# A change to a kernel

A Trainium2 kernel in raw Bass. Each change is traced through the code before it is run; then its result is given, and at the end why.

## The inputs

From the reference program:

~~~python
D_MODEL = 1024
BATCH = 1
SEQ = 512
DEPTH = 1
D_MIX = D_MODEL
D_A = D_MIX // 2
D_B = D_MIX - D_A
HEAD_A = 64
G_A = D_A // HEAD_A
HEAD_B = 64
H_B = D_B // HEAD_B
CHUNK = 128
DECAY_RANK = 64
ICLR_RANK = 64
LN_EPS = 1e-5
GN_EPS = 64e-5
ALPHA = (2 * DEPTH) ** 0.25
BETA = (8 * DEPTH) ** -0.25
N_COLS_A = 3 * D_A
N_COLS_B = 4 * D_B + DECAY_RANK + ICLR_RANK
N_COLS = N_COLS_A + N_COLS_B
DEPTH_2 = 2
CTX_LEN = 256
GRID_W = 64
N_MIXERS = 3
E_BRANCH = 2 * D_MODEL
MLA_HEADS = D_MODEL // 64
MLA_NOPE = 128
MLA_ROPE = 64
MLA_V = 128
MLA_WIDTH = MLA_HEADS * MLA_V
MLA_Q_RANK = D_MODEL // 4
MLA_KV_RANK = D_MODEL // 8
MLA_SPLITS = (MLA_Q_RANK, MLA_Q_RANK + MLA_KV_RANK, MLA_Q_RANK + MLA_KV_RANK + MLA_ROPE)
MLA_IN = MLA_Q_RANK + MLA_KV_RANK + MLA_ROPE + MLA_WIDTH
ROPE_BASE = 10000.0
Q_BLOCK = 128
S5_GROUP = 16
S5_GROUPS = E_BRANCH // S5_GROUP
S5_STATE = 64
S5_CHUNK = 128
DT_MIN = 0.001
DT_MAX = 0.1
CONV_WIDTH = 31
CONV_PAD = CONV_WIDTH // 2
def setup_inputs(seed=0):
    out = dict(first_inputs(seed))
    for name, value in second_inputs(seed + 1).items():
        if name != "x":
            out[name + "_2"] = value
    return out
def setup_inputs(seed=0):
    import zlib
    import numpy as np
    out = dict(_drawn_inputs(seed))
    spreads = {}
    factors = {'b_ada': 3.985,
     'ln_v_g': 8.0,
     'ln_v_b': 8.0,
     'b_spatial': 3.405,
     'w_up': 3.04,
     'k_k': 5.125,
     'k_a': 3.3,
     'gn_g': 7.695,
     'gn_b': 8.0,
     'ln_b': 2.761,
     'c_2': 2.767,
     'ctx_2': 8.0,
     'c_ctx_2': 8.0,
     'b_mod_2': 8.0,
     'mla_w_in_2': 2.946,
     'mla_q_norm_2': 8.0,
     'mla_kv_norm_2': 8.0,
     'mla_w_uq_2': 8.0,
     'mla_w_uk_2': 8.0,
     'mla_w_uv_2': 3.115,
     'mla_w_out_2': 3.155,
     's5_w_in_2': 4.412,
     's5_lam_re_2': 64.0,
     's5_lam_im_2': 64.0,
     's5_log_dt_2': 64.0,
     's5_b_re_2': 64.0,
     's5_b_im_2': 64.0,
     's5_c_re_2': 64.0,
     's5_c_im_2': 64.0,
     's5_d_2': 4.871,
     's5_w_glu_2': 4.421,
     's5_b_glu_2': 51.104,
     's5_w_out_2': 4.358}
    for name, (base, spread) in spreads.items():
        noise = np.random.default_rng([zlib.crc32(name.encode()), seed]).standard_normal(out[name].shape)
        drawn = base * np.exp(spread * noise) if base else spread * noise
        out[name] = __import__('jax').numpy.asarray(drawn.astype(out[name].dtype))
    for name, factor in factors.items():
        out[name] = (out[name] * factor).astype(out[name].dtype)
    return out
~~~

## The kernel

This version passes the check below. Parts that the changes do not touch are left out, as marked.

~~~python
import math
from contextlib import ExitStack
import numpy as np
import concourse.bass as bass
from concourse import mybir
ALU = mybir.AluOpType
ACT = mybir.ActivationFunctionType
AX = mybir.AxisListType
F32 = mybir.dt.float32
F32R = mybir.dt.float32r
P = 128
BANK = 512
D = 1024
KD = D // P
# ... lines 15 to 24 left out
W_IN_TILES = 29
IN_ORDER = [*range(4, 8), *range(0, 4), *range(8, W_IN_TILES)]
# ... lines 27 to 40 left out
SLOT = KD * P
RING = 6
MASKS = ["ident", "ones", "block_ones", "dup", "diag2_lower", "diag2_upper", "incl_upper",
         "strict_upper", "level1", "level2", "level3", "level4", "level5"]
TABLES = {"reset": T, "rope": T}
COLUMNS = [
    ("c", KD), ("b_ada", 3 * KD), ("mu_b", 17), ("w0", NPAIR), ("a0", NPAIR), ("k_k", NPAIR),
# ... lines 48 to 56 left out
def constants():
    r = np.arange(P)
    row, col = r[:, None], r[None, :]
    same = lambda n: row // n == col // n
    masks = {
        "ident": row == col,
        "ones": np.ones((P, P)),
        "block_ones": same(64),
        "dup": row % 64 == col % 64,
        "diag2_lower": same(2) & (col < row),
        "diag2_upper": same(2) & (row < col),
        "incl_upper": same(CHUNK) & (row <= col),
        "strict_upper": same(CHUNK) & (row < col),
    }
    for level in range(1, LEVELS + 1):
        n = 2 ** level
        masks[f"level{level}"] = same(2 * n) & (row // n < col // n)
    out = {k: np.asarray(masks[k], np.float32) for k in MASKS}
    out["reset"] = np.tile((np.arange(T) % CHUNK != 0).astype(np.float32), (P, 1))
    pos = np.arange(T, dtype=np.float32)
    inv = (np.float32(10000.0) ** (-np.arange(16, dtype=np.float32) / np.float32(16))).astype(np.float32)
    ang_r = np.floor(pos / 64)[:, None] * inv
    ang_c = (pos % 64)[:, None] * inv
    ang = np.concatenate([ang_r, ang_r, ang_c, ang_c], axis=-1).astype(np.float32)
    sign = np.repeat(np.array([-1, 1, -1, 1], np.float32), 16)
    out["rope"] = np.concatenate([np.cos(ang).T, (np.sin(ang) * sign).T]).astype(np.float32)
    return np.ascontiguousarray(np.concatenate([out[k] for k in MASKS + list(TABLES)], axis=1))
N_CONST = len(MASKS) * P + sum(TABLES.values())
def weight_stream():
    s = [("w_ada", i, SLOT, ("ada", i)) for i in range(3 * KD)]
    s += [("w_in", i, SLOT, ("in", i)) for i in IN_ORDER]
    s += [("w_mod_0", i, SLOT, ("mod0", i)) for i in range(3 * KD)]
    s += [("w_mod_1", i, SLOT, ("mod1", i)) for i in range(3 * KD)]
    s += [("w_out", i, SLOT, ("out", i)) for i in range(KD)]
    s += [("mla_in", i, SLOT, ("mla_in", i)) for i in range(4)]
    s += [("mla_in", i, SLOT, ("mla_in", i)) for i in range(4, 20)]
    s += [("mla_head", i, 768, ("head", i)) for i in range(HEADS)]
    s += [("mla_out", i, SLOT, ("mla_out", i)) for i in range(2 * KD)]
    s += [("s5_in", i, SLOT, ("s5_in", i)) for i in range(2 * KE)]
    s += [("s5_glu", j, SLOT, ("glu", j)) for i in range(KE) for j in (2 * i, 2 * i + 1, 2 * KE + 2 * i, 2 * KE + 2 * i + 1)]
    s += [("s5_out", i, SLOT, ("s5_out", i)) for i in range(2 * KD)]
    return s
class Count:
    def __init__(self, semaphore, table):
        self.semaphore, self.table, self.value = semaphore, table, 0
    def mark(self, *step):
        self.table[step] = (self.semaphore, self.value)
    def up(self, *step):
        self.value += 1
        if step:
            self.mark(*step)
        return self.value
def build(nc, io, known):
    stream = weight_stream()
    slot_of = {key: n for n, (_, _, _, key) in enumerate(stream)}
    memory = ExitStack()
    with memory:
        psum = memory.enter_context(nc.psum_tensor("psum", [P, 8, BANK], F32))
        pe_done = memory.enter_context(nc.semaphore("pe_done"))
        act_done = memory.enter_context(nc.semaphore("act_done"))
        dve_done = memory.enter_context(nc.semaphore("dve_done"))
# ... lines 118 to 120 left out
        pe_count, act_count = Count("pe", steps), Count("act", steps)
        dve_count, pool_count = Count("dve", steps), Count("pool", steps)
        def at(*step):
            who, count = known.get(step, ("pe", 1))
            return done[who], count
# ... lines 126 to 135 left out
        def sb(stack, name, shape):
            return stack.enter_context(nc.sbuf_tensor(name, [P] + shape, F32))
        ring = sb(memory, "ring", [RING, SLOT])
# ... lines 139 to 143 left out
        ada = misc[:, 0:3 * KD]
        mods = [misc[:, (3 + 6 * i) * KD:(9 + 6 * i) * KD].rearrange("p (i v) -> p i v", v=2) for i in range(2)]
        vec2 = misc[:, 15 * KD:17 * KD].rearrange("p (i v) -> p i v", v=2)
        silu_c = misc[:, 17 * KD:18 * KD].unsqueeze(2)
        def mask(name):
            n = MASKS.index(name)
            return const[:, n * P:(n + 1) * P]
        reset = const[:, len(MASKS) * P:len(MASKS) * P + T]
        rope = const[:, len(MASKS) * P + T:len(MASKS) * P + 2 * T]
        def col(name, i=None):
            a, n = COLUMN_AT[name]
            return cols[:, a:a + n] if i is None else cols[:, a + i:a + i + 1]
        def slot(key):
            return ring[:, slot_of[key] % RING, :]
        def tile_w(key, k, width=P):
            return slot(key)[:, k * width:(k + 1) * width]
        def need_slot(e, key):
            n = slot_of[key]
            e.wait_ge(slot_loaded[n % RING], 16 * (n // RING + 1))
        def bank(n, a=0, b=BANK):
            return psum[:, n, a:b]
        def flat(a, b):
            return psum[:, :, :].rearrange("p b n -> p (b n)")[:, a:b]
# ... lines 167 to 174 left out
        def mod2_place(n, j):
            return psum[0:2, 7 - n % 2 - j // 4, (j % 4) * P:(j % 4 + 1) * P]
        def mod2_pe(pe, n, a, b):
            layer, batch = mod_batch(n)
            for j in range(a, b):
                key = (f"mod{layer}", batch[j])
                need_slot(pe, key)
                for k in range(KD):
                    ins = nc.tensor.matmul(mod2_place(n, j), vec2[:, k, :], tile_w(key, k), start=(k == 0), stop=(k == KD - 1))
                ins.then_inc(pe_done, 1)
                pe_count.up("free", slot_of[key])
                pe_count.mark("mod2", n, "row", j)
        def mod2_rows_dve(dve, n):
            for a, b in ((0, 4), (4, MOD_BATCH)):
                dve.wait_ge(*at("mod2", n, "row", MOD_BATCH - 1))
                nc.vector.tensor_copy(mod_row[0:2, n % 2, a * P:b * P],
                                      psum[0:2, 7 - n % 2 - a // 4, 0:(b - a) * P]).then_inc(dve_done, 1)
                dve.wait_ge(dve_done, dve_count.up("mod2", n, "rows"))
        def mod2_turn_pe(pe, n, b):
            pe.wait_ge(*at("mod2", n, "rows"))
            for j in range(MOD_BATCH):
                ins = nc.tensor.matmul(bank(b, 2 * j, 2 * j + 2), mod_row[0:2, n % 2, j * P:(j + 1) * P],
                                       mask("ident")[0:2, 0:2], start=True, stop=True)
            ins.then_inc(pe_done, 1)
            pe_count.up("mod2", n, "turned")
        def mod2_dve(dve, n, bank_no):
            layer, batch = mod_batch(n)
            a, b = batch[0], batch[-1] + 1
            dve.wait_ge(*at("mod2", n, "turned"))
            nc.vector.tensor_tensor(mods[layer][:, a:b, :], bank(bank_no, 0, 2 * MOD_BATCH).rearrange("p (i v) -> p i v", v=2),
                                    along(col(f"b_mod_{layer}")[:, a:b], 2), ALU.add).then_inc(dve_done, 1)
            dve.wait_ge(dve_done, dve_count.up("mod2", n, "added"))
            if b == 3 * KD:
                nc.vector.tensor_scalar(mods[layer][:, KD:2 * KD, :], mods[layer][:, KD:2 * KD, :], 1.0, None,
                                        ALU.add).then_inc(dve_done, 1)
                dve.wait_ge(dve_done, dve_count.up("mod2", n, "added"))
        def layer_norm_cm(name, z, tokens, sq, stat, gain, shift, eps_col, outs):
            parts = [(flat(5 * BANK, 5 * BANK + T), 0, T)]
            if tokens > T:
                parts = [(flat(5 * BANK - CTX, 5 * BANK), 0, CTX), (flat(5 * BANK, 5 * BANK + T), CTX, T)]
            sums = flat(5 * BANK + T - tokens, 5 * BANK + T)
            def pe_part(pe):
                for what, src in (("mean", z), ("var", sq)):
                    for k in range(KD):
                        pe.wait_ge(*at(name, "z" if what == "mean" else "sq", k))
                        for o, a, n in parts:
                            ins = nc.tensor.matmul(o, mask("ones"), src[:, k, a:a + n],
                                                   start=(k == 0), stop=(k == KD - 1))
                    ins.then_inc(pe_done, 1)
                    pe_count.up(name, what)
# ... lines 225 to 251 left out
        def phase_end(engine, count, phase):
            count.mark("end", phase, count.semaphore)
# ... lines 254 to 256 left out
        HALF_SLOT = SLOT // 2
# ... lines 258 to 260 left out
        def split_weights(name, buffers, keys):
# ... lines 262 to 272 left out
            def dve_part(dve, u):
# ... lines 274 to 276 left out
                if u % 2 == 1:
                    dve_count.mark("free", slot_of[keys[u // 2]])
            def pool_part(pool, u):
# ... lines 280 to 282 left out
                if u % 2 == 1:
                    pool_count.mark("free", slot_of[keys[u // 2]])
# ... lines 285 to 303 left out
                                    ALU.subtract).then_inc(dve_done, 1)
            dve.wait_ge(dve_done, dve_count.up(name, "rest", k))
        def start_dve(dve):
            for i, v in enumerate((LN_EPS, GN_EPS, NORM_EPS, 1e-12)):
                nc.vector.memset(eps[:, i:i + 1], v).then_inc(dve_done, 1)
                dve.wait_ge(dve_done, dve_count.up())
            dve.wait_ge(small_loaded, 32)
            dve_count.mark("eps")
        first = ExitStack()
        hT = sb(first, "hT", [KD, T])
        ada_row = hT[:, 0:6, :].rearrange("p k t -> p (k t)")
        def ada_act(act):
            act.wait_ge(small_loaded, 32)
            nc.scalar.activation(silu_c[:, :, 0], col("c"), ACT.Silu).then_inc(act_done, 1)
            act.wait_ge(act_done, act_count.up())
            for i, name in enumerate(("c_ctx_2", "c_2")):
                nc.scalar.activation(vec2[:, :, i], col(name), ACT.Silu).then_inc(act_done, 1)
                act.wait_ge(act_done, act_count.up("vectors"))
        def ada_pe(pe):
            pe.wait_ge(*at("vectors"))
            for i in range(3 * KD):
                need_slot(pe, ("ada", i))
                for k in range(KD):
                    ins = nc.tensor.matmul(psum[0:1, i // 4, (i % 4) * P:(i % 4 + 1) * P], silu_c[:, k, :],
                                           tile_w(("ada", i), k), start=(k == 0), stop=(k == KD - 1))
                ins.then_inc(pe_done, 1)
                pe_count.up("free", slot_of[("ada", i)])
                pe_count.mark("ada", "sum", i)
            for n in range(6):
                pe.wait_ge(*at("ada", "row", n))
                for i in range(4 * n, 4 * n + 4):
                    ins = nc.tensor.matmul(bank(7, i, i + 1), ada_row[0:1, i * P:(i + 1) * P], mask("ones")[0:1, 0:1],
                                           start=True, stop=True)
            ins.then_inc(pe_done, 1)
            pe_count.up("ada", "turned")
        def ada_dve(dve):
            for n in range(6):
                dve.wait_ge(*at("ada", "sum", 4 * n + 3))
                nc.vector.tensor_copy(ada_row[0:1, n * BANK:(n + 1) * BANK], psum[0:1, n, :]).then_inc(dve_done, 1)
                dve.wait_ge(dve_done, dve_count.up("ada", "row", n))
            dve.wait_ge(*at("ada", "turned"))
            nc.vector.tensor_tensor(ada, bank(7, 0, 3 * KD), col("b_ada"), ALU.add).then_inc(dve_done, 1)
            dve.wait_ge(dve_done, dve_count.up())
            nc.vector.tensor_scalar(ada[:, KD:2 * KD], ada[:, KD:2 * KD], 1.0, None, ALU.add).then_inc(dve_done, 1)
            dve.wait_ge(dve_done, dve_count.up())
            dve.wait_ge(x_loaded, 16)
            for k in range(KD):
                nc.vector.tensor_scalar(hT[:, k, :], xT[:, k, :], ada[:, KD + k:KD + k + 1],
                                        ada[:, k:k + 1], ALU.mult, ALU.add).then_inc(dve_done, 1)
                dve.wait_ge(dve_done, dve_count.up("hT", k))
        rkvg = sb(first, "rkvg", [16, T])
        wdad = sb(first, "wdad", [T])
# ... lines 356 to 369 left out
        mixT = hT
        def h_split_act(act):
            for k in range(KD):
                act.wait_ge(*at("hT", k))
                split_act(act, "h_split", h_split, hT, k)
        def h_split_dve(dve):
            for k in range(KD):
                split_dve(dve, "h_split", h_split, hT, k)
        def project_pe(pe):
            values = split_values(h_split)
            for job, m in enumerate(IN_ORDER):
                b = 1 + job % 5
                if job >= 5:
                    pe.wait_ge(*at("in", "evac", job - 5))
                if job < 4:
                    need_slot(pe, ("in", m))
                    for tt in range(TT):
                        for k in range(KD):
                            pe.wait_ge(*at("hT", k))
                            ins = nc.tensor.matmul(bank(b, tt * P, (tt + 1) * P), hT[:, k, tt * P:(tt + 1) * P],
                                                   tile_w(("in", m), k), start=(k == 0), stop=(k == KD - 1))
                    ins.then_inc(pe_done, 1)
                    pe_count.up("in", "mm", job)
                    pe_count.mark("free", slot_of[("in", m)])
# ... lines 394 to 398 left out
                pe_count.mark("in", "mm", job)
        def project_pool(pool):
            for u in range(2 * (W_IN_TILES - 4)):
                in_w_pool(pool, u)
        def project_dve(dve):
# ... lines 404 to 407 left out
            for i in range(17):
# ... lines 409 to 413 left out
                nc.vector.scalar_tensor_tensor(out=dst, in0=diff[:, :], scalar=col("mu_b", i),
                                               in1=prev[:, i % 2, 1:T + 1], op0=ALU.mult, op1=ALU.add).then_inc(dve_done, 1)
                dve.wait_ge(dve_done, dve_count.up("shifted", i))
        def gmlp_norm(dve):
# ... lines 418 to 420 left out
            nc.vector.tensor_reduce(vstat[:, 0, :], v3, AX.X, ALU.add).then_inc(dve_done, 1)
# ... lines 422 to 428 left out
            nc.vector.tensor_reduce(vstat[:, 2, :], s3, AX.X, ALU.add).then_inc(dve_done, 1)
# ... lines 430 to 438 left out
            nc.vector.tensor_tensor(vT[:, :, :], vT[:, :, :], over(lnv[:, 1, :], TT), ALU.add).then_inc(dve_done, 1)
# ... lines 440 to 445 left out
        def project_act(act):
            for job in range(W_IN_TILES + 1):
                if 4 <= job < W_IN_TILES:
# ... lines 449 to 454 left out
        def project_one(act, job, m):
            b = 1 + job % 5
            act.wait_ge(*at("in", "mm", job))
            if m < 4:
                nc.scalar.activation(uT[:, m, :], bank(b), ACT.Gelu_apprx_tanh).then_inc(act_done, 1)
                act.wait_ge(act_done, act_count.up("in", "evac", job))
            elif m < 8:
# ... lines 462 to 464 left out
                act.wait_ge(act_done, act_count.up("in", "evac", job))
                if m == 7:
                    act_count.mark("v_gelu")
            elif m < 12:
                nc.scalar.activation(gT[:, m - 8, :], bank(b), ACT.Silu).then_inc(act_done, 1)
                act.wait_ge(act_done, act_count.up("in", "evac", job))
                act_count.mark("silu_g", m - 8)
            else:
# ... lines 473 to 478 left out
                act.wait_ge(act_done, act_count.up("in", "evac", job))
                act_count.mark("raw", i)
# ... lines 481 to 486 left out
        def mixing_pe(pe):
            pe.wait_ge(*at("w_sp"))
            pe.wait_ge(*at("v_norm"))
            for q in range(4):
                if q < 2:
                    pe.wait_ge(*at("in", "evac", W_IN_TILES - 1))
                else:
                    pe.wait_ge(*at("mixed", q - 2))
                for e in range(2):
                    g = 2 * q + e
                    for tt in range(TT):
                        ins = nc.tensor.matmul(psum[64 * e:64 * e + 64, 6 + q % 2, tt * P:(tt + 1) * P],
# ... lines 499 to 502 left out
        def mixing_dve(dve):
            dve.wait_ge(*at("in", "mm", W_IN_TILES - 1))
            for q in range(4):
                dve.wait_ge(*at("mixing", q))
                m3 = mixT[:, q, :].rearrange("p (t c) -> p t c", t=TT)
                nc.vector.tensor_tensor(m3, bank(6 + q % 2).rearrange("p (t c) -> p t c", t=TT),
                                        over(b_sp[:, q, :], TT), ALU.add).then_inc(dve_done, 1)
# ... lines 510 to 518 left out
        up = sb(rw, "up", [D_B])
# ... lines 520 to 545 left out
        def rwkv_start_dve(dve):
            nc.vector.tensor_scalar(kscale[:, 0, :], col("k_a"), -1.0, 1.0, ALU.mult, ALU.add).then_inc(dve_done, 1)
# ... lines 548 to 555 left out
        def rwkv_prep_pe(pe, q):
# ... lines 557 to 572 left out
            nc.tensor.matmul(bank(2), mask("block_ones"), tmp[:, :], start=True, stop=True).then_inc(pe_done, 1)
# ... lines 574 to 576 left out
            nc.tensor.matmul(bank(3), mask("block_ones"), tmp[:, :], start=True, stop=True).then_inc(pe_done, 1)
# ... lines 578 to 580 left out
            for tt in range(TT):
# ... lines 582 to 586 left out
                for n, src in enumerate((a_cm[:, ts], be_cm[:, ts], ke_cm[:, ts], rkvg[:, 8 + q, ts])):
                    ins = nc.tensor.transpose(bank(4 + tt, n * P, (n + 1) * P), src, mask("ident"))
                ins.then_inc(pe_done, 1)
                pe_count.up("rw", q, "turned", tt)
        def rwkv_prep_act(act, q):
# ... lines 592 to 594 left out
            nc.scalar.activation(a_cm[:, :], bank(0), ACT.Sigmoid, bias=col("w0", q)).then_inc(act_done, 1)
            act.wait_ge(act_done, act_count.up("rw", q, "decay_sig"))
            act.wait_ge(*at("rw", q, "a_raw"))
            nc.scalar.activation(b_rate[:, :], bank(1), ACT.Sigmoid, bias=col("a0", q)).then_inc(act_done, 1)
# ... lines 599 to 611 left out
            for tt in range(TT):
                act.wait_ge(*at("rw", q, "turned", tt))
# ... lines 614 to 616 left out
        def rwkv_prep_dve(dve, q):
# ... lines 618 to 624 left out
            v.tensor_tensor_scan(g_cm[:, :], reset, a_cm[:, :], 0.0, ALU.mult, ALU.add).then_inc(dve_done, 1)
# ... lines 626 to 633 left out
            v.tensor_scalar(k_new[:, :], k_, col("k_k", q), None, ALU.mult).then_inc(dve_done, 1)
# ... lines 635 to 643 left out
            v.tensor_scalar(k_new[:, :], b_rate[:, :], col("k_a", q), kscale[:, 0, q:q + 1], ALU.mult, ALU.add).then_inc(dve_done, 1)
# ... lines 645 to 798 left out
        def rwkv_unit_pool(pool, q):
            for level in range(1, LEVELS + 1):
                for e in range(2):
# ... lines 802 to 806 left out
                    nc.gpsimd.tensor_tensor(unit["AL", e][:, level % 2, :, :], unit["AT", e][:, :, :],
                                            over(mask(f"level{level}"), TT), ALU.mult).then_inc(pool_done, 1)
                    pool.wait_ge(pool_done, pool_count.up("rw", q, ("AL", level), e))
        def rwkv_unit_dve(dve, q):
            v = nc.vector
            for e in range(2):
# ... lines 813 to 815 left out
                v.tensor_tensor(Z[:, :, :], tt4(bank(b)), over(mask("diag2_lower"), TT), ALU.mult).then_inc(dve_done, 1)
                dve.wait_ge(dve_done, dve_count.up())
                v.tensor_tensor(Z[:, :, :], Z[:, :, :], over(mask("ident"), TT), ALU.add).then_inc(dve_done, 1)
# ... lines 819 to 821 left out
                v.tensor_tensor(ZT[:, :, :], unit["AT", e][:, :, :], over(mask("diag2_upper"), TT), ALU.mult).then_inc(dve_done, 1)
                dve.wait_ge(dve_done, dve_count.up())
                v.tensor_tensor(ZT[:, :, :], ZT[:, :, :], over(mask("ident"), TT), ALU.add).then_inc(dve_done, 1)
# ... lines 825 to 838 left out
            for level in range(1, LEVELS + 1):
                for e in range(2):
# ... lines 841 to 843 left out
                    if level < LEVELS:
                        v.tensor_tensor(Z[:, :, :], tt4(bank(b + 2)), Z[:, :, :], ALU.add).then_inc(dve_done, 1)
                        dve.wait_ge(dve_done, dve_count.up("rw", q, ("Z", level), e))
                    v.tensor_tensor(ZT[:, :, :], tt4(bank(b + 3)), ZT[:, :, :], ALU.add).then_inc(dve_done, 1)
                    dve.wait_ge(dve_done, dve_count.up("rw", q, ("ZT", level), e))
            dve.wait_ge(*at("rw", q, "r_read", 1))
            v.tensor_tensor(r_read[:, :], bank(2), rkvg[:, q, :], ALU.add).then_inc(dve_done, 1)
# ... lines 851 to 853 left out
            for c in range(NCHUNK):
                src = bank(4 * (c % 2), (c // 2) * HEAD, (c // 2 + 1) * HEAD)
                for e in range(2):
                    v.scalar_tensor_tensor(out=carry[half(e), c, half(e)], in0=mask("ident")[half(e), half(e)],
                                           scalar=ends[half(e), c, CHUNK - 1:CHUNK], in1=src[half(e), :],
                                           op0=ALU.mult, op1=ALU.add).then_inc(dve_done, 1)
# ... lines 860 to 864 left out
            for c in range(NCHUNK - 1):
                dve.wait_ge(*at("rw", q, "state_mm", c))
                for e in range(2):
                    v.tensor_tensor(states[half(e), c + 1, half(e)], bank(7, c * HEAD, (c + 1) * HEAD)[half(e), :],
                                    inject[half(e), c, :], ALU.add).then_inc(dve_done, 1)
# ... lines 870 to 872 left out
        def group_norm_pe(pe):
            mod2_turn_pe(pe, 2 * NPAIR - 1, 4)
            for q in range(NPAIR):
                pe.wait_ge(*at("rw", q, "y_copied"))
                nc.tensor.matmul(bank(2 * (q % 2)), mask("block_ones"), rkvg[:, q, :], start=True, stop=True).then_inc(pe_done, 1)
                pe_count.up("gn", q, "sum")
                pe.wait_ge(*at("gn", q, "sq"))
                nc.tensor.matmul(bank(2 * (q % 2) + 1), mask("block_ones"), tmp[:, :], start=True, stop=True).then_inc(pe_done, 1)
                pe_count.up("gn", q, "ss")
        def group_norm_act(act):
# ... lines 883 to 886 left out
            for q in range(NPAIR):
                nc.scalar.activation(rkvg[:, 12 + q, :], rkvg[:, 12 + q, :], ACT.Silu).then_inc(act_done, 1)
                act.wait_ge(act_done, act_count.up("gn", q, "gate"))
        def group_norm_dve(dve):
            mod2_dve(dve, 2 * NPAIR - 1, 4)
            v = nc.vector
            for q in range(NPAIR):
                y = rkvg[:, q, :]
                dve.wait_ge(*at("gn", q, "sum"))
                v.scalar_tensor_tensor(out=y, in0=bank(2 * (q % 2)), scalar=-1.0 / HEAD, in1=y, op0=ALU.mult, op1=ALU.add).then_inc(dve_done, 1)
# ... lines 897 to 904 left out
                v.tensor_scalar(y, y, col("gn_g", q), col("gn_b", q), ALU.mult, ALU.add).then_inc(dve_done, 1)
                dve.wait_ge(dve_done, dve_count.up())
                v.tensor_tensor(y, y, rkvg[:, 4 + q, :], ALU.add).then_inc(dve_done, 1)
                dve.wait_ge(dve_done, dve_count.up())
            for q in range(NPAIR):
                dve.wait_ge(*at("gn", q, "gate"))
# ... lines 911 to 939 left out
        def out_dve(dve):
            for k in range(KD):
                split_dve(dve, "mix_split", mix_split, mixT, k)
            for m in range(KD):
# ... lines 944 to 946 left out
                nc.vector.scalar_tensor_tensor(out=xT[:, m, :], in0=bank(m % 4), scalar=ada[:, 2 * KD + m:2 * KD + m + 1],
                                               in1=xT[:, m, :], op0=ALU.mult, op1=ALU.add).then_inc(dve_done, 1)
# ... lines 949 to 965 left out
        dve_tmp = sb(layers, "dve_tmp", [2 * PAIRS // KE * (STEP + 1) * GS])
# ... lines 967 to 985 left out
        def mla_h_dve(dve):
            dve.wait_ge(ctx_loaded, 16)
            for k in range(KD):
                nc.vector.tensor_scalar(h2[:, k, 0:CTX], ctxT[:, k, :], mods[0][:, KD + k, 0:1], mods[0][:, k, 0:1],
                                        ALU.mult, ALU.add).then_inc(dve_done, 1)
                dve.wait_ge(dve_done, dve_count.up())
                nc.vector.tensor_scalar(h2[:, k, CTX:TC], xT[:, k, :], mods[0][:, KD + k, 1:2], mods[0][:, k, 1:2],
                                        ALU.mult, ALU.add).then_inc(dve_done, 1)
                dve.wait_ge(dve_done, dve_count.up("h2", k))
        def mla_in_pe(pe):
            for m in range(20):
                b = 2 * (m % 3)
                need_slot(pe, ("mla_in", m))
                if m >= 3:
                    pe.wait_ge(*at("mla_in", "evac", m - 3))
# ... lines 1001 to 1012 left out
                        ins = nc.tensor.matmul(o, mask("ones"), sq3[:, 0, a:a + n], start=True, stop=True)
# ... lines 1014 to 1020 left out
                            ins = nc.tensor.matmul(o, mask("ones"), (sq3[:, 1, a:a + n], h2q[:, a:a + n])[i],
                                                   start=(i == 0), stop=(i == 1))
                    ins.then_inc(pe_done, 1)
                    pe_count.up("q_ss")
                if m == 12:
                    pe.wait_ge(*at("kr_rotated"))
                    pe.wait_ge(*at("q_std"))
                    nc.tensor.matmul(bank(6), mask("dup"), q_pos[:, 0, :], start=True, stop=True).then_inc(pe_done, 1)
# ... lines 1029 to 1135 left out
        def mla_in_act(act):
            for m in range(20):
                act.wait_ge(*at("mla_in", "mm", m))
                src = both(2 * (m % 3))
                if m < 2:
                    nc.scalar.activation(qn[:, m, :], src, ACT.Copy).then_inc(act_done, 1)
                    act.wait_ge(act_done, act_count.up("mla_in", "evac", m))
                    if m == 0:
                        s5_setup_act(act)
                elif m == 2:
                    nc.scalar.activation(ckv[:, :], src, ACT.Copy).then_inc(act_done, 1)
                    act.wait_ge(act_done, act_count.up("mla_in", "evac", m))
                elif m == 3:
                    nc.scalar.activation(q_nope[:, :], src, ACT.Copy).then_inc(act_done, 1)
                    act.wait_ge(act_done, act_count.up("mla_in", "evac", m))
# ... lines 1151 to 1156 left out
                else:
                    nc.scalar.activation(gate2[:, m - 4, :], src, ACT.Silu).then_inc(act_done, 1)
                    act.wait_ge(act_done, act_count.up("mla_in", "evac", m))
# ... lines 1160 to 1166 left out
        def mla_in_dve(dve):
            v = nc.vector
            dve.wait_ge(*at("mla_in", "evac", 3))
# ... lines 1170 to 1192 left out
            v.tensor_copy(ckv_tm[:, :, :].rearrange("p (b k) c -> p b k c", b=2),
                          psum[:, 6:8, 0:3 * P].rearrange("p b (k c) -> p b k c", k=3)).then_inc(dve_done, 1)
# ... lines 1195 to 1202 left out
        def head_pe(pe, h):
# ... lines 1204 to 1246 left out
            def project(hh, what):
# ... lines 1248 to 1250 left out
                if what == "nope":
                    need_slot(pe, ("head", hh))
                    if hh == 0:
                        pe.wait_ge(*at("qn"))
                        pe.wait_ge(*at("ckv_tm"))
                        pe.wait_ge(*at("mla_in", "evac", 19))
# ... lines 1257 to 1314 left out
        def exp_act(act, n):
# ... lines 1316 to 1318 left out
            if n >= 3:
                act.wait_ge(*at("turned", n - 3))
# ... lines 1321 to 1323 left out
        def pt_act(act, n):
            u = n % UNITS
            act.wait_ge(*at("turned", n))
# ... lines 1327 to 1337 left out
        def proj_act(act, what, h):
            if h >= HEADS:
                return
            act.wait_ge(*at("proj", what, h))
# ... lines 1342 to 1417 left out
        def mla_out_dve(dve):
            v = nc.vector
            for m in range(KD):
                dve.wait_ge(*at("mla_out", m))
                for i, (src, (o, a, n)) in enumerate(zip((ctxT, xT), parts_of(2 * (m % 2)))):
                    v.tensor_scalar(h2[:, m, a:a + n], src[:, m, :], ALPHA_2, None, ALU.mult).then_inc(dve_done, 1)
                    dve.wait_ge(dve_done, dve_count.up())
                    v.scalar_tensor_tensor(out=h2[:, m, a:a + n], in0=o, scalar=mods[0][:, 2 * KD + m, i:i + 1],
                                           in1=h2[:, m, a:a + n], op0=ALU.mult, op1=ALU.add).then_inc(dve_done, 1)
# ... lines 1427 to 1460 left out
        def s5_start_dve(dve):
            v = nc.vector
            for k in range(KD):
                v.tensor_scalar(h3[:, k, :, 0:C_CTX], ctxT[:, k, :].rearrange("p (c s) -> p s c", s=STEP),
                                mods[1][:, KD + k, 0:1], mods[1][:, k, 0:1], ALU.mult, ALU.add).then_inc(dve_done, 1)
                dve.wait_ge(dve_done, dve_count.up())
                v.tensor_scalar(h3[:, k, :, C_CTX:C_ALL], xT[:, k, :].rearrange("p (c s) -> p s c", s=STEP),
                                mods[1][:, KD + k, 1:2], mods[1][:, k, 1:2], ALU.mult, ALU.add).then_inc(dve_done, 1)
                dve.wait_ge(dve_done, dve_count.up("h3", k))
            dve.wait_ge(small_loaded, 48)
            v.tensor_tensor(eye[0:2 * GS, :], mask("ident")[0:2 * GS, 0:GS], mask("ident")[0:2 * GS, GS:2 * GS],
                            ALU.add).then_inc(dve_done, 1)
# ... lines 1473 to 1475 left out
        def b_bar_pool(pool, m):
            def tt(o, a, b, op, *key):
                nc.gpsimd.tensor_tensor(o, a, b, op).then_inc(pool_done, 1)
                pool.wait_ge(pool_done, pool_count.up(*key))
# ... lines 1480 to 1486 left out
            for ri, op in ((0, ALU.subtract), (1, ALU.add)):
# ... lines 1488 to 1490 left out
        def b_pow_pool(pool, m):
            def tt(o, a, b, op, *key):
                nc.gpsimd.tensor_tensor(o, a, b, op).then_inc(pool_done, 1)
                pool.wait_ge(pool_done, pool_count.up(*key))
# ... lines 1495 to 1498 left out
            for d in range(2):
# ... lines 1500 to 1508 left out
                tt(o_im, o_im, part, ALU.add, "s5", "b_pow", m)
# ... lines 1510 to 1531 left out
        def table_level(engine, e, done_sem, count, m, n, tmp):
# ... lines 1533 to 1537 left out
            for o, a, b, op in ((x, c[:, :, 1:1 + w], cn, ALU.mult), (y, s[:, :, 1:1 + w], sn, ALU.mult),
                                (c[:, :, n + 1:n + 1 + w], x, y, ALU.subtract),
                                (x, s[:, :, 1:1 + w], cn, ALU.mult), (y, c[:, :, 1:1 + w], sn, ALU.mult),
                                (s[:, :, n + 1:n + 1 + w], x, y, ALU.add)):
                e.tensor_tensor(o, a, b, op).then_inc(done_sem, 1)
                engine.wait_ge(done_sem, count.up())
            count.mark("s5", "table", m, n)
# ... lines 1545 to 1560 left out
        def u_project_pe(pe, m, s):
# ... lines 1562 to 1568 left out
            for k in range(KD):
                ins = nc.tensor.matmul(psum[0:C_ALL, s // 4, (s % 4) * P:(s % 4 + 1) * P], h3[:, k, s, :],
                                       tile_w(("s5_in", m), k), start=(k == 0), stop=(k == KD - 1))
            if s % 4 == 3:
                ins.then_inc(pe_done, 1)
                pe_count.up("s5", "u_mm", m, s // 4)
                if s == STEP - 1:
                    pe_count.mark("free", slot_of[("s5_in", m)])
        def u_act(act, m, hf):
# ... lines 1578 to 1582 left out
            src = psum[0:C_ALL, hf, :].rearrange("p (s g i) -> p g s i", s=4, i=GS)
# ... lines 1584 to 1586 left out
        def b_split_act(act, m):
# ... lines 1588 to 1592 left out
            for e in range(2):
                nc.scalar.activation(b_bar_split[:, :, :, e, :], b_bar, ACT.Copy,
                                     scale=mask("block_ones")[:, 64 * e:64 * e + 1]).then_inc(act_done, 1)
                act.wait_ge(act_done, act_count.up("s5", "b_split", m))
        def lags_pe(pe, m, hf):
# ... lines 1598 to 1604 left out
            for pair in (2 * hf, 2 * hf + 1):
                for i, (d, lo) in enumerate(((1, 1), (0, 0))):
                    a = 256 * (pair % 2) + 112 * i
                    for ri in range(2):
                        ins = nc.tensor.matmul(psum[0:2 * GS, 4, a:a + P], b_bar_split[:, ri, 2 * pair + d, :, :],
# ... lines 1610 to 1613 left out
        def lags_dve(dve, m):
# ... lines 1615 to 1617 left out
            for hf in range(2):
# ... lines 1619 to 1621 left out
                src = psum[rows, 4, :].rearrange("p (g n) -> p g n", g=2)[:, :, 0:240]
# ... lines 1623 to 1631 left out
            nc.vector.tensor_tensor(zero_lag, zero_lag, diagonal, ALU.add).then_inc(dve_done, 1)
            dve.wait_ge(dve_done, dve_count.up("s5", "lag", m))
        def turn_pe(pe, n):
# ... lines 1635 to 1642 left out
            for d in range(2):
                for ri in range(2):
                    j = 2 * d + ri
                    ins = nc.tensor.transpose(bank(2, j * P, (j + 1) * P),
                                              b_pow[:, m % 2, ri, 2 * pair + d, :, :].rearrange("p s i -> p (s i)"), mask("ident"))
# ... lines 1648 to 1652 left out
            for e in range(2):
                src = u_tm[0:C_ALL, m % 2, 2 * pair + e, :, :].rearrange("p s i -> p (s i)")
                ins = nc.tensor.transpose(bank(3, e * C_ALL, (e + 1) * C_ALL), src, mask("ident")[0:C_ALL, 0:C_ALL])
# ... lines 1656 to 1675 left out
        def x_pe(pe, n):
# ... lines 1677 to 1681 left out
            for d in range(2):
                for ri in range(2):
                    j = 2 * d + ri
                    for e in range(2):
                        ins = nc.tensor.matmul(psum[half(e), 6, j * C_ALL:(j + 1) * C_ALL],
                                               b_pow_t[:, n % 2, j, half(e)], u_t[:, n % 2, d, e, :], start=True, stop=True)
            ins.then_inc(pe_done, 1)
            pe_count.up("s5", "x", n)
        def state_dve(dve, n):
            v = nc.vector
            m, pair = divmod(n, TILE_PAIRS)
            def tt(o, a, b, op, *key):
                v.tensor_tensor(o, a, b, op).then_inc(dve_done, 1)
                dve.wait_ge(dve_done, dve_count.up(*key))
            x = bank(6, 0, 4 * C_ALL).rearrange("p (d r c) -> p d r c", d=2, r=2)
            both_parts = lambda i, a, b: (table[:, m % 2, i, 2 * pair:2 * pair + 2, a:b].unsqueeze(2)
                                          .broadcast_to([P, 2, 2, b - a]))
            dve.wait_ge(*at("s5", "x", n))
            tt(mod_c, x, both_parts(0, 0, C_ALL), ALU.mult)
            tt(mod_s, x, both_parts(1, 0, C_ALL), ALU.mult, "s5", "x_read", n)
            tt(mod_c[:, :, 0, :], mod_c[:, :, 0, :], mod_s[:, :, 1, :], ALU.add)
            tt(mod_c[:, :, 1, :], mod_c[:, :, 1, :], mod_s[:, :, 0, :], ALU.subtract)
            for d in range(2):
                decay = decay8[:, 2 * n + d:2 * n + d + 1].broadcast_to([P, C_ALL])
                for ri in range(2):
                    v.tensor_tensor_scan(zs[:, d, ri, :], decay, mod_c[:, d, ri, :], 0.0, ALU.mult, ALU.add).then_inc(dve_done, 1)
# ... lines 1708 to 1713 left out
            for d in range(2):
                for ri, op in enumerate((ALU.subtract, ALU.add)):
# ... lines 1716 to 1718 left out
        def y_pe(pe, n):
# ... lines 1720 to 1726 left out
            for e in range(2):
                o = psum[0:C_LAT, 5 + 2 * e, 0:P]
# ... lines 1729 to 1735 left out
        def y_act(act, n):
# ... lines 1737 to 1740 left out
            for e in range(2):
                g = 2 * pair + e
                nc.scalar.activation(y_tm[0:C_LAT, :, g * GS:(g + 1) * GS],
                                     psum[0:C_LAT, 5 + 2 * e, 0:P].rearrange("p (t i) -> p t i", i=GS), ACT.Copy).then_inc(act_done, 1)
                act.wait_ge(act_done, act_count.up("s5", "y_tm", n))
        def y_turn_pe(pe, m):
            pe.wait_ge(*at("s5", "y_tm", TILE_PAIRS * (m + 1) - 1))
            pe.wait_ge(*at("s5", "b_pow_t", min(TILE_PAIRS * (m + 1) + 1, PAIRS - 1)))
            for s in range(STEP):
                ins = nc.tensor.transpose(bank(2, s * C_LAT, (s + 1) * C_LAT), y_tm[0:C_LAT, s, :], mask("ident")[0:C_LAT, 0:C_LAT])
# ... lines 1751 to 1829 left out
        def gates_pe(pe):
            for i in range(KE):
# ... lines 1832 to 1834 left out
                for k in range(KD):
                    ins = nc.tensor.matmul(bank(i % 2), tile_w(("s5_in", KE + i), k), h3[:, k, :, C_CTX:C_ALL],
# ... lines 1837 to 1839 left out
                pe_count.mark("free", slot_of[("s5_in", KE + i)])
# ... lines 1841 to 1855 left out
        def glu_pe(pe):
            for i in range(KE):
# ... lines 1858 to 1862 left out
                for hf in range(2):
# ... lines 1864 to 1866 left out
                    pe_count.mark("glu_mm", i, hf)
        def glu_sig_act(act, i):
# ... lines 1869 to 1871 left out
            nc.scalar.activation(sig[:, i % 2, :], bank(3 + 2 * (i % 3)), ACT.Sigmoid, bias=col("b_glu", KE + i)).then_inc(act_done, 1)
# ... lines 1873 to 1880 left out
        def glu_out_dve(dve, i):
            dve.wait_ge(*at("glu_sig", i))
            nc.vector.scalar_tensor_tensor(out=glu_tmp[:, i % 2, :], in0=bank(2 + 2 * (i % 3)), scalar=col("b_glu", i),
                                           in1=sig[:, i % 2, :], op0=ALU.add, op1=ALU.mult).then_inc(dve_done, 1)
# ... lines 1885 to 1894 left out
        def s5_out_pe(pe):
            for m in range(KD):
# ... lines 1897 to 1903 left out
                pe_count.mark("s5_out", m)
# ... lines 1905 to 1926 left out
        def residual3_dve(dve, m):
# ... lines 1928 to 1931 left out
            nc.vector.scalar_tensor_tensor(out=z3[:, m, :], in0=bank(m % 2), scalar=mods[1][:, 2 * KD + m, 1:2],
                                           in1=z3[:, m, :], op0=ALU.mult, op1=ALU.add).then_inc(dve_done, 1)
            dve.wait_ge(dve_done, dve_count.up("residual3", m))
            dve_count.mark("ln3", "z", m)
        ln3_pe, ln3_act, ln3_dve = layer_norm_cm("ln3", z3, T, sq_3, stat_3, lambda k: col("ln_g_21", k), lambda k: col("ln_b_21", k), eps[:, 2:3],
# ... lines 1937 to 1945 left out
        def _(sp):
# ... lines 1947 to 1983 left out
                        sp.wait_ge(*at("s5", "y", TILE_PAIRS * (tile - 1) - 1))
                    for s in range(STEP):
                        sp.dma_start(lag_m[GS * s:GS * (s + 1), tile % 2, :, :],
                                     io["lags"][tile % 2][:, :, (7 - s) * GS:(7 - s) * GS + P]).then_inc(lags_moved[2 + tile % 2], 16)
                if n >= RING:
                    sp.wait_ge(*at("free", n - RING))
                sp.dma_start(ring[:, n % RING, 0:floats], io[tensor][i]).then_inc(slot_loaded[n % RING], 16)
            output_sync(sp)
        @block.tensor
        def _(pe):
            ada_pe(pe)
            project_pe(pe)
            mixing_pe(pe)
            phase_end(pe, pe_count, "projections")
            for q in range(NPAIR):
                rwkv_prep_pe(pe, q)
                rwkv_unit_pe(pe, q)
            group_norm_pe(pe)
            phase_end(pe, pe_count, "rwkv")
            out_pe(pe)
            ln1_pe(pe)
            phase_end(pe, pe_count, "first_block")
# ... lines 2006 to 2041 left out
            phase_end(act, act_count, "s5")
            gates_act(act)
            glu_act(act)
            s5_out_act(act)
            ln3_act(act)
        @block.vector
        def _(dve):
            start_dve(dve)
            ada_dve(dve)
            h_split_dve(dve)
            project_dve(dve)
            mixing_dve(dve)
            phase_end(dve, dve_count, "projections")
            rwkv_start_dve(dve)
            for q in range(NPAIR):
                rwkv_prep_dve(dve, q)
                rwkv_unit_dve(dve, q)
            group_norm_dve(dve)
            phase_end(dve, dve_count, "rwkv")
            out_dve(dve)
            ln1_dve(dve)
            phase_end(dve, dve_count, "first_block")
# ... lines 2064 to 2106 left out
def lay_out(i):
# ... lines 2108 to 2110 left out
    v = {
        "c": i["c"][0], "b_ada": i["b_ada"], "mu_b": i["mu_b"], "w0": i["w0"], "a0": i["a0"], "k_k": i["k_k"],
# ... lines 2113 to 2123 left out
    o["w_ada"] = tiles(i["w_ada"], KD)
# ... lines 2125 to 2169 left out
~~~

## The check

Each version is built for the chip and then run in the instruction-level simulator with its race detector on. The run must end, and the outputs must be finite and agree with the reference within bounds. A version can fail by a data race, a semaphore race, a deadlock, NaN or inf, wrong values, a read of memory that it has not written, or a refusal by the build. The simulator fills memory that was never written with NaN and refuses most reads of bytes that still belong to an earlier tile. The race detector takes semaphore waits and drains, with what follows from them, as order. Queue order serves between TensorE's matmuls and transposes, except in the row-tile case below; on another engine it does not order a compute instruction's write after an earlier compute instruction's read, whatever the distance. It also counts as data races, when nothing orders them, two engines on one PSUM bank and 32-partition quadrant, reads included; two matmuls from different row tiles of one tiling mode into one bank and quadrant; and two Pool instructions in which different Q7 cores both read or both write the same 16 partitions, the cores being counted from each operand's start partition. A wait on an engine's compute instruction covers its earlier compute instructions. Most reads of SBUF or PSUM bytes last written under another tensor's name are refused, padding included.

## Change 1, to the kernel above

~~~diff
--- before.py
+++ after.py
@@ -1692,7 +1692,7 @@
             m, pair = divmod(n, TILE_PAIRS)
             def tt(o, a, b, op, *key):
                 v.tensor_tensor(o, a, b, op).then_inc(dve_done, 1)
-                dve.wait_ge(dve_done, dve_count.up(*key))
+                dve_count.up(*key)
             x = bank(6, 0, 4 * C_ALL).rearrange("p (d r c) -> p d r c", d=2, r=2)
             both_parts = lambda i, a, b: (table[:, m % 2, i, 2 * pair:2 * pair + 2, a:b].unsqueeze(2)
                                           .broadcast_to([P, 2, 2, b - a]))
~~~

### Trace

1. The single hunk is in `state_dve`, in its local helper `tt`. The line `dve.wait_ge(dve_done, dve_count.up(*key))` becomes `dve_count.up(*key)`. The Vector engine no longer waits on its own completion after each `tt` call. Touched in the printed lines: `mod_c`, `mod_s`, PSUM bank 6, `table`, `zs`, the semaphore `dve_done`, and the step keys passed to `tt`. No shape or index changes.

2. Counting. `v.tensor_tensor(...).then_inc(dve_done, 1)` still adds one per call, and `dve_count.up(*key)` still adds one to the Python count and marks the key. So `at("s5", "x_read", n)` resolves to the same value as before. A later `dve.wait_ge(dve_done, ...)` still has a reachable target, so no wait asks for a count that is never produced. Deadlock is not introduced by this.

3. The calls in order for one `n`, taking n = 0 (m = 0, pair = 0):
 (a) `tt(mod_c, x, both_parts(0, 0, C_ALL), ALU.mult)` writes all of `mod_c`, reading bank 6.
 (b) `tt(mod_s, x, both_parts(1, 0, C_ALL), ALU.mult, "s5", "x_read", n)` writes all of `mod_s`.
 (c) `tt(mod_c[:, :, 0, :], mod_c[:, :, 0, :], mod_s[:, :, 1, :], ALU.add)` reads what (a) and (b) wrote.
 (d) the same for index 1 with `mod_s[:, :, 0, :]` and subtract.
 (e) `v.tensor_tensor_scan(zs[:, d, ri, :], decay, mod_c[:, d, ri, :], ...)` reads what (c) and (d) wrote.

4. Is there a wait between (b) and (c)? The printed lines from (a) to (d) are four consecutive `tt` calls with no other statement between them. The wait inside `tt` was the only one. After removal nothing stands between the write of `mod_s` in (b) and its read in (c).

5. Could queue order on the Vector engine close this? The Trainium skill's VectorE page says that the drain after each DVE op is a start-to-start gap and not a data-visibility fence, and that a same-engine read after write without a semaphore has been measured stale. The check takes semaphore waits and explicit drains as order and lets queue order serve between TensorE's matmuls and transposes, except in the row-tile case. So (b) to (c), adjacent on the engine, is an unordered write and read of `mod_s`.

6. Are the bytes truly shared? (b) writes `mod_s` over d = 0..1, r = 0..1, and all C_ALL columns; (c) reads r = 1 for both d. That is half the buffer, on all 128 partitions. (a) against (c) overlaps on `mod_c` r = 0 likewise, with (b) lying between. (d) overlaps (a) and (b) on the other halves. The overlap is exact, not merely neighbouring.

7. The scan at (e): for d = 0, ri = 0 it reads `mod_c[:, 0, 0, :]`, written by (c), with (d) between. For ri = 1 it reads what (d) wrote. Whether a wait follows each scan is in the omitted lines 1708 to 1713; before the first scan the printed lines carry none. This is a second unordered pair.

8. Does the cross-engine use of `x_read` suffer? PE may overwrite bank 6 after waiting on the count of (b). The increment is attached to (b) itself, and a wait on a compute instruction covers the earlier compute instructions on that engine, so (a) is covered too. Values are unchanged, so this use closes.

9. Later trips. At a middle n the same chain repeats, and at n = PAIRS - 1 as well. Writes of `mod_c` in (a) after the earlier trip's reads depend partly on omitted lines; the finding does not need them. The `tt` calls inside the later `for d` loop with `(ALU.subtract, ALU.add)` sit in omitted lines 1716 to 1718 and are left unjudged.

10. Semaphore race question: `dve_done` is incremented here by the Vector engine alone in printed code, and increments follow its instruction stream, so a wait at a given count is still met by the same increment. Shapes, dtypes and operands are as before, so the build has no new operand to refuse. Whether stale data would also spoil values is secondary: the detector meets the pair at the first trip.

11. Weighing: the missing order between (b) and (c) is certain on every schedule, at n = 0, well before any output is compared. The scan pair follows it. The forecast is a data race on `mod_s` / `mod_c` between consecutive Vector instructions.

Verdict before the run: it fails with a data race (chance of passing: 3 in 100).

### Result

The version failed with a data race.

~~~text
RaceCondition: Single-core race (core 0)
READ(dve_tmp) without proper synchronization with prior op WRITE(dve_tmp) which is DVE instruction #1179, but this READ is only synchronized with DVE instructions through #1178.
Prior Instruction I-20190 : DVE TensorTensor wait:S[pe_done]>=726 out=[dt.float32@dve_tmp_set:[[1152, 128], [1, 384]]] in=[dt.float32@psum_set+3072:[[4096, 128], [1, 384]], dt.float32@table_set:[[3072, 128], [96, 2], [0, 2], [1, 96]]] op=AluOpType.mult  update:S[dve_done]++1
Current Instruction I-20192 : DVE TensorTensor out=[dt.float32@dve_tmp_set:[[1152, 128], [192, 2], [1, 96]]] in=[dt.float32@dve_tmp_set:[[1152, 128], [192, 2], [1, 96]], dt.float32@dve_tmp_set+480:[[1152, 128], [192, 2], [1, 96]]] op=AluOpType.add  update:S[dve_done]++1
~~~

## Trying a fix

Steps 4 and 6 found this: `I-20190`, number 1179, is (a) writing `mod_c`; `I-20192` is (c), covered only through 1178. Waits are needed after (b) and (d). Left-out `tt` calls likely chain too, so waiting stays the default; only (a) and (c) skip it.

~~~diff
--- before.py
+++ after.py
@@ -1691,14 +1691,16 @@
             v = nc.vector
             m, pair = divmod(n, TILE_PAIRS)
-            def tt(o, a, b, op, *key):
+            def tt(o, a, b, op, *key, wait=True):
                 v.tensor_tensor(o, a, b, op).then_inc(dve_done, 1)
-                dve_count.up(*key)
+                count = dve_count.up(*key)
+                if wait:
+                    dve.wait_ge(dve_done, count)
             x = bank(6, 0, 4 * C_ALL).rearrange("p (d r c) -> p d r c", d=2, r=2)
             both_parts = lambda i, a, b: (table[:, m % 2, i, 2 * pair:2 * pair + 2, a:b].unsqueeze(2)
                                           .broadcast_to([P, 2, 2, b - a]))
             dve.wait_ge(*at("s5", "x", n))
-            tt(mod_c, x, both_parts(0, 0, C_ALL), ALU.mult)
+            tt(mod_c, x, both_parts(0, 0, C_ALL), ALU.mult, wait=False)
             tt(mod_s, x, both_parts(1, 0, C_ALL), ALU.mult, "s5", "x_read", n)
-            tt(mod_c[:, :, 0, :], mod_c[:, :, 0, :], mod_s[:, :, 1, :], ALU.add)
+            tt(mod_c[:, :, 0, :], mod_c[:, :, 0, :], mod_s[:, :, 1, :], ALU.add, wait=False)
             tt(mod_c[:, :, 1, :], mod_c[:, :, 1, :], mod_s[:, :, 0, :], ALU.subtract)
             for d in range(2):
~~~

The wait after (b) covers (a), and the wait after (d) covers (c) before the scans. Within each pair the outputs are disjoint: `mod_c` against `mod_s`, then index 0 against index 1, and neither reads what the other writes. Every count still advances once per instruction. The remaining risk is a left-out line that uses these buffers without its own wait; the passing version makes that unlikely, since left-out `tt` calls wait as before. Chance of passing: 95 in 100.

The patched version passed the check.

The run confirms that the waits after (b) and (d) are enough for the printed calls; the patched version was not run on a chip. The patch cures the fault. Two of the four printed calls keep the change, (a) and (c): no wait stands between either and the call after it. It gives the change up for (b), (d) and the left-out calls, where "likely chain too" is a guess. No run tested either skipped wait alone.

## Why change 1 failed

The check takes semaphore waits and drains as order and lets queue order serve between TensorE's matmuls and transposes, except in the row-tile case; the message shows that Vector queue order did not order this read after the write. Before the change, the wait inside `tt` held the engine after each call until that call had completed. Without it no wait stands between the write of `mod_c` in (a) and its read in (c).

On a chip the harm is open. The Trainium skill calls the Vector drain no data-visibility fence, but also reports that one intervening Vector op removed the stale read. The reported pair has (b) between. The adjacent pair (b) to (c) on `mod_s` has none, yet (c) reaches that buffer's tail only in its second 96-element run, unlike the measured case that reads only a tail. Not run on a chip.

The trace in hindsight. The forecast was right. Steps 4 and 5 decided it. Step 11 puts "the missing order between (b) and (c)" first and forecasts a race "between consecutive Vector instructions". The message names the write of (a) and the read of (c), which have (b) between them, the `mod_c` overlap that step 6 had noted. The pair (b) to (c) is unordered as well, though the message does not name it. Step 5 cites the stale-read measurement without the same page's remark that one intervening Vector op removed it. The second fault of step 7, the scan reading `mod_c`, is absent from the patched version for the printed writers, since the wait after (d) covers (c) as well. Step 8's use of `x_read` by TensorE rests on left-out lines. The message gives no `n`, so "at n = 0" is likely, not shown.

To carry over. When a wait is removed from a helper that issues Vector instructions, list each pair of calls where a later one reads what an earlier one wrote, or writes what an earlier one read or wrote, including pairs with another call between, and look for any other semaphore wait or drain that orders them.
